# A change to a kernel

A Trainium2 kernel in raw Bass. Each change is traced through the code before it is run; then its result is given, and at the end why.

## The inputs

From the reference program:

~~~python
D_MODEL = 1024
BATCH = 1
SEQ = 256
DEPTH = 2
GRID_W = 64
CTX_LEN = 256
HEAD_DIM = 64
ATTN_HEADS = 8
KV_HEADS = 2
Q_PER_KV = ATTN_HEADS // KV_HEADS
ATTN_WIDTH = ATTN_HEADS * HEAD_DIM
KV_WIDTH = KV_HEADS * HEAD_DIM
WINDOW = 128
BLOCK = 128
FOURIER_GROUPS = 4
FOURIER_GROUP_DIM = 64
FOURIER_WIDTH = FOURIER_GROUPS * FOURIER_GROUP_DIM
CONV_GROUPS = 4
CONV_WIDTH = 256
CONV_TAPS = 3
MIX_WIDTH = ATTN_WIDTH + FOURIER_WIDTH + CONV_WIDTH
PROJ_SIZES = (ATTN_WIDTH, KV_WIDTH, KV_WIDTH, ATTN_WIDTH,
              FOURIER_WIDTH, FOURIER_WIDTH,
              CONV_WIDTH, CONV_WIDTH, CONV_WIDTH, CONV_WIDTH)
PROJ_WIDTH = 2 * ATTN_WIDTH + 2 * KV_WIDTH + 2 * FOURIER_WIDTH + 4 * CONV_WIDTH
ROPE_FREQS = HEAD_DIM // 4
ROPE_BASE = 10000.0
NORM_EPS = 1e-6
N_EVEN = (DEPTH + 1) // 2
N_ODD = DEPTH // 2
N_MOD = 9
D_FF = 2816
EPS = 1e-6
DA_HEADS = 4
DA_HD = 64
DA_VD = 2 * DA_HD
ML_HEADS = 4
ML_QK = 64
ML_V = 128
ML_CONV = 3
GLA_HEADS = 4
GLA_K = 128
CHUNK = 64
def setup_inputs(seed=0):
    out = dict(first_inputs(seed))
    for name, value in second_inputs(seed + 1).items():
        if name != "x":
            out[name + "_2"] = value
    return out
def setup_inputs(seed=0):
    import zlib
    import numpy as np
    out = dict(_drawn_inputs(seed))
    spreads = {}
    factors = {'b_mod': 3.092,
     'sink': 21.561,
     'conv_b': 8.0,
     'mlstm_conv_b_2': 3.831,
     'mlstm_norm_g_2': 3.322}
    for name, (base, spread) in spreads.items():
        noise = np.random.default_rng([zlib.crc32(name.encode()), seed]).standard_normal(out[name].shape)
        drawn = base * np.exp(spread * noise) if base else spread * noise
        out[name] = jnp.asarray(drawn.astype(out[name].dtype))
    for name, factor in factors.items():
        out[name] = (out[name] * factor).astype(out[name].dtype)
    return out
~~~

## The kernel

This version passes the check below. Parts that the changes do not touch are left out, as marked.

~~~python
import math
from contextlib import ExitStack
import numpy as np
import concourse.bass as bass
from concourse import mybir
F32 = mybir.dt.float32
U32 = mybir.dt.uint32
F32R = mybir.dt.float32r
ALU = mybir.AluOpType
ACT = mybir.ActivationFunctionType
AX = mybir.AxisListType
P = 128
D = 1024
KC = D // P
SEQ = 256
CTX = 256
NT = SEQ + CTX
TT = NT // P
DEPTH = 2
# ... lines 20 to 36 left out
RING = 4
# ... lines 38 to 40 left out
SEG = 256
# ... lines 42 to 51 left out
        axis, half, f = (p % 64) // 32, (p % 32) // 16, p % 16
# ... lines 53 to 94 left out
class Phase:
    def __init__(self, kind, rises, **kw):
        self.kind, self.rises, self.kw, self.start = kind, rises, kw, {}
    def at(self, name, k=0):
        return self.start.get(name, 0) + k
def gemm_rises(n, per, evac, fed, sumsq):
    r = {"unit_done": n * per, "w_hi": n * per - (0 if fed else LEAD)}
    r["w_ready"] = r["w_hi"]
    for j in range(4):
        r[f"bank_free{j}"] = len(range(j // 2, n, 2)) if evac == "tok" else len(range(j, n, 4))
    if evac == "swiglu":
        r["g_hi_ready"] = r["g_ready"] = n // 2
    if sumsq == "y":
        r["sq_ready"] = n
    elif sumsq:
        r.update({"sq_ready": n, "sq_used": n - 1, "sums_clear": 1})
    return r
HALF_NORM = {"ms_sum": 1, "rms_ready": 1, "diag_ready": 1, "rstd_ready": 1}
HALF_H = {"t_ready": KC, "hi_ready": KC, "h_ready": KC}
OUT_ORDER = (4, 5, 6, 7, 0, 1, 2, 3)
def plan():
# ... lines 116 to 121 stand in the diff
        for name, count in (rises or {}).items():
# ... lines 123 to 135 stand in the diff
        add("squares", {"sq_ready": KC, "sq_used": KC - 1, "sums_clear": 1}, nt=nt)
    def norm(mode, nt, n=0, **kw):
        r = {"ms_sum": 1, "rms_ready": 1, "diag_ready": nt // SEQ, "rstd_ready": nt // SEQ}
        if mode == "pre":
            r.update({"t_ready": KC, "hi_ready": KC, "h_ready": KC})
        else:
            r["normed"] = KC * (nt // SEQ)
        add("norm", r, mode=mode, nt=nt, n=n, **kw)
    def feed():
        add("feed", {"w_hi": LEAD, "w_ready": LEAD})
    out_rises = {"hi_ready": KC, "h_ready": KC, "w_hi": LEAD, "w_ready": LEAD}
    queue = [dict(block=b, l=l, seg0=0, segs=(3, 9)[b] * D // SEG) for b in range(2) for l in range(DEPTH)]
    def mod(segs):
        m = dict(queue[0])
        queue[0]["seg0"] += segs
        add("mod", {"mod_rows": segs, "mod_cols": segs, "mod_sum0": segs // 2, "mod_sum1": segs // 2,
                    "mod_kept": segs}, host=None, n=segs, **m)
    def modvec(block, l, parts=(0,), which=(0, 1)):
        add("modvec", {"mod_ready": 1}, block=block, l=l, parts=parts, which=which)
    add("setup", {"rows_T": 1, "rows_sb": 1, "s_ready": 2})
    add("load", {"tokens_T": 8, **{f"bank_free{b}": 1 for b in range(8)}})
    squares(NT)
    for l in range(DEPTH):
        both = l < DEPTH - 1
        nt = NT if both else SEQ
        if l == 0:
            mod(2 * D // SEG)
# ... lines 163 to 165 left out
            norm("pre", NT, block=0, l=l, n=0)
            gemm(("w_in", l), 0, 4, "copy", dst=0, hper=2)
            gemm(("w_in", l), 512, 4, "copy", dst=4, hper=2)
            gemm(("w_in", l), 1024, 6, "copy", dst=8, hper=4)
            add("gates", {"gates_done": 1}, nt=nt)
            gemm(("w_in", l), 1792, 8, "copy", dst=14, fed=False, hper=4)
            modvec(0, 0, (1,))
            modvec(0, 1, (0,))
# ... lines 174 to 182 stand in the diff
                 rises={"hi_ready": 2, "h_ready": 4})
            gemm(("w_in", l), 512, 2, "copy", dst=4)
            gemm(("w_in", l), 2304, 4, "copy", tok=(0, nt), dst=18, fed=False)
            modvec(0, 1, (1,))
            modvec(1, 0, (0,), (0,))
        tiles = TT if both else 2
        na, sets = 8 * tiles, tiles // 2
        add("mix1", {"v_T": 1, "v_sb": 1, "k_swapped": 1, "roped": 1, "gates_done": 1, "scores_ready": na, "negmax_ready": na,
                     "probs_raw": na, "probsT_done": na, "probsT_sb": na, "pv_done": na, "sink_args": tiles, "sink_exp": tiles,
                     "att_kept": tiles, "att_T": 4, "att_gated": 4, "dft1": 2 * sets, "dft1_sb": 2 * sets, "dft2": 2, "dft2_sb": 2,
                     "dft3": 2, "dft3_gated": 2, "conv_done": 1, **({} if both else {"ctx2_T": 4, "ctx2_sb": 4}), **out_rises}, l=l, both=both)
# ... lines 194 to 201 stand in the diff
            gemm(("w_out", l), 512, 4, "post", tok=(0, nt), dst=4, l=l, sumsq="y", order=OUT_ORDER, clear=False, adds=3, extra="pre_ctx2", norm=(2, 0),
                 first=1, done=(2, 0, 0), rises={"sq_used": 3, "t_ready": 6, "hi_ready": 8, "h_ready": 8})
            add("mask", {})
    for l in range(DEPTH):
        last = l == DEPTH - 1
        if l:
            modvec(1, l, (0, 1, 2))
        def ffn(i, nt, hpers):
            w = ("ffn_w_in_2", l, i)
            if (l, i) == (0, 0):
                add("head", {"unit_done": 4, "w_hi": 4, "w_ready": 4, "c_done": 2, **{f"bank_free{b}": 1 for b in range(4)}, "ms_sum": 2, "rms_ready": 2,
                             "diag_ready": 2, "rstd_ready": 2, "added": 4, "presq": 4, "pre_added": 2, **HALF_H,
                             "sg_half": 4, "gh_hi": 4, "g_half": 2, "g_ready": 2}, w=w)
            else:
                norm("pre", nt, block=1, l=l, n=2 * i)
            for half in range(2):
                if (l, i, half) == (0, 0, 0):
                    gemm(w, 2 * P, 2 * FH - 4, "swiglu", tok=(0, nt), dst=2, hper=hpers[0])
                    modvec(1, 0, (0,), (1,))
                else:
                    gemm(w, half * FH * P, 2 * FH, "swiglu", tok=(0, nt), dst=0, hper=hpers[2 * half])
# ... lines 223 to 271 left out
def build_program(nc, t, const, out):
    phases, total = plan()
    seen = {}
    with ExitStack() as stack:
# ... lines 276 to 286 left out
        def over(name, base, at, shape, dt=F32):
# ... lines 288 to 290 left out
        big3 = big[:, :].rearrange("p (c n) -> p c n", n=NT)
# ... lines 292 to 306 left out
        w_hi = over("w_hi", "scr", 0, [P, RING, KC, P], F32R)
# ... lines 308 to 318 left out
        ps = stack.enter_context(nc.psum_tensor("ps", [P, 8, BANK], F32))
# ... lines 320 to 326 left out
        presq = work[:, 2048:4096].rearrange("p (s n) -> p s n", n=NT)
# ... lines 328 to 341 left out
        def S(name):
            if name not in sems:
                sems[name] = stack.enter_context(nc.semaphore(name))
            return sems[name]
# ... lines 346 to 371 left out
        def weight(key):
            w = t[key[0]]
            for i in key[1:]:
                w = w[i]
            return w
        def evacuated(eng, p):
            for b in range(8):
                if p.at(f"bank_free{b}"):
                    eng.wait_ge(S(f"bank_free{b}"), p.at(f"bank_free{b}"))
# ... lines 381 to 383 left out
        def turns(eng, n, step, peel=False):
# ... lines 385 to 398 left out
        def hosted(p, j, js):
# ... lines 400 to 418 left out
        def sp_setup(eng, p):
            vectors(eng, rows1, ROWS1)
            eng.dma_start(ident, const[:, 0:P]).then_inc(S("rows_in"), 16)
            for i, n in enumerate(("x", "ctx")):
                eng.dma_start(xstage[:, 2 * i:2 * i + 2, :], t[n].rearrange("(a p) d -> p a d", p=P)).then_inc(S("tokens_in"), 16)
            eng.wait_ge(S("zeroed"), ZEROED)
            first = next(q for q in phases if q.kind == "mod")
# ... lines 426 to 453 left out
        def sp_segment(eng, p, i, per_turn, x):
            m = p.kw["host"] or p.kw
            blk, l = m["block"], m["l"]
            w = (t["w_mod"], t["ada_w_2"])[blk][l].rearrange("(k p) n -> p k n", p=P)
            b = (t["b_mod"], t["ada_b_2"])[blk]
            par = x % 2
            cols = bass.ds((i * per_turn + (m["seg0"] + x)) * SEG, SEG)
            before = p.at(f"mod_sum{par}") + x // 2
            if before or not isinstance(i, int):
                eng.wait_ge(S(f"mod_sum{par}"), i * (per_turn // 2) + before)
            eng.dma_start(modw[:, par], w[:, :, cols]).then_inc(mod_full[par], 16)
            eng.dma_start(modb[0:2, par, :], b[l:l + 1, cols].broadcast_to([2, SEG])).then_inc(mod_full[par], 16)
        def sp_mod(eng, p):
            for i, _ in pairs(eng, p.kw["n"]):
                if isinstance(i, int):
# ... lines 469 to 492 stand in the diff
            k = p.kw
            w, ks, u0, per, step = weight(k["w"]), k["ks"], p.at("unit_done"), k["per"], k["step"]
            w3 = w.rearrange("(k p) n -> p k n", p=P)
            if u0 == first_deep:
                eng.wait_ge(S("mod_rows"), total["mod_rows"])
            for i, js, _ in turns(eng, k["n"], step):
                for j in js:
                    for s in range(per):
                        u = u0 + j * per + s
                        slot, full, _, again = arrival(u)
                        if u >= STAGE:
                            eng.wait_ge(S("w_ready"), i * (step * per) + (u - again + 1))
# ... lines 505 to 507 left out
                        elif k["evac"] == "tok":
                            col = i * (4 * P) + (k["col0"] + (2 * j + s) * P)
                        else:
                            col = i * (4 * P) + (k["col0"] + j * P)
                            first = k["row0"] + sum(ks[:s])
                            rows = slice(first, first + ks[s])
# ... lines 514 to 517 left out
        def sp_store(eng, p):
# ... lines 519 to 533 left out
        def pe_load(eng, p):
            eng.wait_ge(S("tokens_in"), 32)
# ... lines 536 to 540 left out
        def pe_rows(eng, p, i, per_turn, x, rounds):
            m = p.kw["host"] or p.kw
            par = x % 2
            eng.wait_ge(mod_full[par], i * (16 * per_turn) + (16 * p.at("mod_rows") + 32 * (x // 2) + 32))
            if p.at(f"mod_sum{par}") + x // 2 or not isinstance(i, int):
                eng.wait_ge(S(f"mod_sum{par}"), i * (per_turn // 2) + (p.at(f"mod_sum{par}") + x // 2))
            for k in range(KC):
                j = k % 4
                last = mm(ps[32 * j:32 * j + 32, 4 + par, 0:SEG], svec[:, m["block"], k, :], modw[:, par, k, :], start=k < 4, stop=k >= 4)
            up(last, "mod_rows", rounds)
        def pe_cols(eng, p, i, per_turn, x, rounds):
            par = x % 2
            eng.wait_ge(S(f"mod_sum{par}"), i * (per_turn // 2) + (p.at(f"mod_sum{par}") + x // 2 + 1))
            if p.at("mod_kept") + x or not isinstance(i, int):
                eng.wait_ge(S("mod_kept"), i * per_turn + (p.at("mod_kept") + x))
            for c in range(2):
                last = tr(ps[:, 6, c * P:(c + 1) * P], modr[:, par, c * P:(c + 1) * P], ident)
            up(last, "mod_cols", rounds)
        def pe_mod(eng, p):
            segs = p.kw["n"]
# ... lines 561 to 567 left out
        def pe_norm(eng, p):
# ... lines 569 to 572 left out
            eng.wait_ge(S("sq_used"), p.at("sq_used"))
            for a in range(nt // P):
                mm(ps[:, 5, a * 64:(a + 1) * 64], sqsum[:, a * P:(a + 1) * P], ones[:, 0:64], start=a == 0, stop=False, skip_group_check=True)
            eng.wait_ge(S("sq_ready"), p.at("sq_ready"))
# ... lines 577 to 580 left out
            for v in range(nt // SEQ):
                eng.wait_ge(S("diag_ready"), p.at("diag_ready", v + 1))
# ... lines 583 to 585 left out
        def pe_half_sums(v, parts, first, final):
            for a in range(2):
                for n, part in enumerate(parts):
                    last = mm(half_sums(v)[:, a * 64:(a + 1) * 64], part[:, a * P:(a + 1) * P], ones[:, 0:64],
                              start=first and a + n == 0, stop=final and n == len(parts) - 1, skip_group_check=True)
            return last
        def pe_post_sums(eng, p, v, used, ready, k):
            eng.wait_ge(S("sq_used"), used)
            pe_half_sums(v, [sqsum[:, v * SEQ:(v + 1) * SEQ]], True, False)
            eng.wait_ge(S("sq_ready"), ready)
            up(pe_half_sums(v, [sq[:, 1, v * SEQ:(v + 1) * SEQ]], False, True), "ms_sum")
        def pe_pre_sums(eng, p, v):
            eng.wait_ge(S("pre_added"), p.at("pre_added", 2))
            pe_half_sums(v, [presq[:, 0, 0:SEQ], presq[:, 0, SEQ:NT]], True, False)
            eng.wait_ge(S("presq"), p.at("presq", 4))
            up(pe_half_sums(v, [presq[:, 3, 0:SEQ], presq[:, 3, SEQ:NT]], False, True), "ms_sum")
        def pe_half_rstd(eng, p, v, k):
            eng.wait_ge(S("diag_ready"), p.at("diag_ready", k))
            up(mm(rstd_of(v), onesPP, diag[:, v * SEQ:(v + 1) * SEQ], start=True, stop=True), "rstd_ready")
        W_X = (("hi", "hi"), ("hi", "lo"), ("lo", "hi"))
        def pe_cross(eng, p):
            u0 = p.at("unit_done")
            w_part, x_part = {"hi": w_hi, "lo": w_lo}, {"hi": h_hi, "lo": h_lo}
            for half in range(2):
# ... lines 610 to 615 stand in the diff
                        for wp, xp in W_X:
# ... lines 617 to 628 stand in the diff
        def pe_head(eng, p):
            u0 = p.at("unit_done")
            w_part, x_part = {"hi": w_hi, "lo": w_lo}, {"hi": h_hi, "lo": h_lo}
            for half in (1, 0):
                cols = slice(half * SEQ, (half + 1) * SEQ)
                for q in range(2):
                    bank = 2 * q + 1 - half
                    eng.wait_ge(S(f"bank_free{bank}"), p.at(f"bank_free{bank}"))
                    if half:
                        eng.wait_ge(S("w_ready"), u0 + 2 * q + 2)
                    for n in range(KC):
                        if q == 0:
                            eng.wait_ge(S("h_ready"), p.at("h_ready", n + 1 - KC * half))
                        for j in range(2):
                            for wp, xp in W_X:
                                last = mm(ps[:, bank, j * SEQ:(j + 1) * SEQ], w_part[wp][:, (u0 + 2 * q + j) % RING, n, :], x_part[xp][:, n, cols],
                                          start=n + j == 0 and wp == xp, stop=n == KC - 1 and wp == "lo", skip_group_check=True)
                        if half and (q, n) == (0, 1):
                            for name in ("mod_sum1", "mod_kept"):
                                eng.wait_ge(S(name), p.at(name))
                            pe_post_sums(eng, p, 0, p.at("sq_used"), p.at("sq_ready"), 1)
                        if half and (q, n) == (0, 4):
                            pe_half_rstd(eng, p, 0, 1)
                    up(last, "c_done") if half else up(last, "unit_done", by=2)
                if half:
                    pe_pre_sums(eng, p, 0)
                    pe_half_rstd(eng, p, 0, 2)
        def pe_extra(eng, p, j):
            what = p.kw["extra"]
            if what == "post_c" and j == 0 or what == "pre_c" and j == 0 and p.kw["first"] == 0:
# ... lines 659 to 664 stand in the diff
                up(pe_half_sums(1, [presq[:, 3, 0:SEQ], presq[:, 3, SEQ:NT]], False, True), "ms_sum")
            if what == "sum_ctx2" and j == 1:
                pe_pre_sums(eng, p, 1)
            if what == "sum_ctx2" and j == 2:
                pe_half_rstd(eng, p, 1, 1)
        def pe_gemm(eng, p):
            k = p.kw
            a, b = k["tok"]
            ks, u0, per, step, evac = k["ks"], p.at("unit_done"), k["per"], k["step"], k["evac"]
            w_part = {"hi": w_hi, "lo": w_lo}
            x_part = {"hi": h_hi, "lo": h_lo} if k["src"] == "h" else {"hi": g_hi, "lo": g_lo}
            x_ready, x_chunks = ("h_ready", KC) if k["src"] == "h" else ("g_ready", FH)
            def weights(i, u):
                eng.wait_ge(S("w_ready"), i * (step * per) + (u + 1))
# ... lines 679 to 681 left out
            def chunk(j, u, c, x, first, final):
                for wp, xp in W_X:
                    last = mm(ps[:, j, 0:b - a], w_part[wp][:, u % RING, c, :], x_part[xp][:, x, a:b],
                              start=first and wp == xp, stop=final and wp == "lo")
                return last
            def product(i, j, rounds):
                for s, kc in enumerate(ks):
                    u = u0 + j * per + s
                    weights(i, u)
                    if s == 0:
                        eng.wait_ge(S(f"bank_free{j}"), p.at(f"bank_free{j}") + i)
# ... lines 693 to 699 left out
            def product_pair(i, rounds):
                for j in range(2):
                    weights(i, u0 + j)
                    eng.wait_ge(S(f"bank_free{j}"), p.at(f"bank_free{j}") + i)
# ... lines 704 to 709 left out
            def token_pair(i, j, rounds):
# ... lines 711 to 714 left out
                for tile in range(TT):
                    bank = 2 * j + tile // 2
                    if tile % 2 == 0:
                        eng.wait_ge(S(f"bank_free{bank}"), p.at(f"bank_free{bank}") + i)
# ... lines 719 to 764 left out
        def act_squares(eng, p):
            nt = p.kw["nt"]
            eng.wait_ge(S("tokens_T"), p.at("tokens_T"))
            for c in range(KC):
                eng.wait_ge(S(f"bank_free{c}"), p.at(f"bank_free{c}"))
                act_square(eng, p, resid[:, c, 0:nt], 0, c, 1)
        def act_square(eng, p, src, i, j, rounds):
            if p.at("sq_used") + j >= 2:
                eng.wait_ge(S("sq_used"), i * 4 + (p.at("sq_used") + j - 1))
            up(act(sq[:, j % 2, 0:src.shape[-1]], src, ACT.Square), "sq_ready", rounds)
        def act_norm(eng, p):
# ... lines 776 to 778 left out
            eng.wait_ge(S("ms_sum"), p.at("ms_sum", 1))
            up(act(rms, ps[:, 5, 0:nt // 2:64], ACT.Sqrt, scale=1.0 / D, bias=epsc[:, :]), "rms_ready")
            if mode == "pre":
                m = 2 * p.kw["block"] + p.kw["l"]
                for c in range(KC):
                    eng.wait_ge(S("t_ready"), p.at("t_ready", c + 1))
                    for v in range(nt // SEQ):
                        sh = modT[m][:, p.kw["n"] * 24 + c, v:v + 1]
                        cols = slice(v * SEQ, (v + 1) * SEQ)
# ... lines 788 to 793 left out
        def act_half_root(eng, p, v, k):
            eng.wait_ge(S("ms_sum"), p.at("ms_sum", k))
# ... lines 796 to 798 left out
        def act_half_high(eng, p, v, c, m, n):
            eng.wait_ge(S("t_ready"), p.at("t_ready", c + 1 - chain_done(p)[0]))
            cols = slice(v * SEQ, (v + 1) * SEQ)
# ... lines 802 to 804 left out
        def act_cross(eng, p):
            l, u0, used = p.kw["l"], p.at("unit_done"), p.at("sq_used")
            def keep(half, k):
                cols = slice(half * SEQ, (half + 1) * SEQ)
                eng.wait_ge(S("unit_done"), u0 + k + 1) if half else eng.wait_ge(S("x_done"), p.at("x_done", k + 1))
                if half == 0:
                    eng.wait_ge(S("sq_used"), used + k - 1)
                elif k >= 2:
                    eng.wait_ge(S("sq_used"), used + k + 2)
                up(act(sq[:, k % 2, cols], ps[:, k, cols], ACT.Square), "sq_ready")
                up(act_post_half(eng, p, l, k, 4 + k, half), f"bank_free{k}")
            def pair_square(n):
                eng.wait_ge(S("added"), p.at("added", n + 1))
# ... lines 818 to 839 left out
        def act_head(eng, p):
# ... lines 841 to 843 left out
            for n in range(4):
                eng.wait_ge(S("added"), p.at("added", n + 1))
# ... lines 846 to 850 left out
            def gate(half, q):
                cols, bank = slice(half * SEQ, (half + 1) * SEQ), 2 * q + 1 - half
                eng.wait_ge(S("c_done"), p.at("c_done", q + 1)) if half else eng.wait_ge(S("unit_done"), u0 + 2 * q + 2)
# ... lines 854 to 861 left out
        def act_extra(eng, p, j):
            what = p.kw["extra"]
            if what == "post_c" and j:
                eng.wait_ge(S("added"), p.at("added", j))
                act_pair_square(eng, p, 1, j - 1)
            if what == "sum_c" and j == 0:
                eng.wait_ge(S("added"), p.at("added"))
# ... lines 869 to 876 left out
        def act_split(eng, u, i=0, turn=0, rounds=1):
            slot, full, arrived, _ = arrival(u, i, turn)
            eng.wait_ge(full, arrived)
            if u >= RING:
                eng.wait_ge(S("unit_done"), i * turn + (u - RING + 1))
            up(act(w_hi[:, u % RING], slot, ACT.Copy), "w_hi", rounds)
        def act_feed(eng, p, units=range(LEAD)):
# ... lines 884 to 887 left out
        def act_presplit(eng, p):
            if p.kw["l"]:
                eng.wait_ge(S("mod_rows"), p.at("mod_rows"))
            w, parts = (wlr, wlr_p) if p.kw["l"] else (wgate, wgate_p)
            eng.wait_ge(S("unit_done"), p.at("unit_done"))
# ... lines 893 to 897 left out
        def act_gemm(eng, p):
# ... lines 899 to 903 left out
            for i, js, rounds in turns(eng, k["n"], step, peel=k["peel"]):
                for j in js:
# ... lines 906 to 916 left out
                    if evac == "swiglu" and j % 2 == 0:
                        eng.wait_ge(S("unit_done"), i * turn + (u0 + j + 1))
                        eng.wait_ge(S(f"bank_free{j + 1}"), p.at(f"bank_free{j + 1}") + i)
                        up(act(sg[:, j // 2, 0:n], ps[:, j, 0:n], ACT.Silu), f"bank_free{j}", rounds)
                    elif evac == "tok":
                        eng.wait_ge(S("unit_done"), i * turn + (u0 + 2 * j + 2))
                        up(act(tok_dst(k, i, j, 0), tok_out(j, 0), ACT.Copy), f"bank_free{2 * j}", rounds)
                    elif evac == "copy" and j % 2 and not k["sumsq"]:
                        eng.wait_ge(S("unit_done"), i * turn + (u0 + j + 1))
                        up(act(gemm_dst(k, i, j, n), ps[:, j, 0:n], ACT.Copy), f"bank_free{j}", rounds)
                    if evac == "post":
                        eng.wait_ge(S("unit_done"), u0 + j + 1)
# ... lines 929 to 932 left out
                    elif k["sumsq"]:
                        eng.wait_ge(S(f"bank_free{j}"), p.at(f"bank_free{j}") + i + 1)
# ... lines 935 to 975 left out
        def dve_rows(eng, p, i, per_turn, x, rounds):
            par = x % 2
            eng.wait_ge(S("mod_rows"), i * per_turn + (p.at("mod_rows") + x + 1))
            up(V.tensor_tensor(modr[:, par, :], ps[:, 4 + par, 0:SEG], modb[:, par, :], ALU.add), f"mod_sum{par}", rounds)
        def dve_cols(eng, p, i, per_turn, x, rounds):
            m = p.kw["host"] or p.kw
            flat = modT[2 * m["block"] + m["l"]][:, :, :].rearrange("p c v -> p (c v)")
            eng.wait_ge(S("mod_cols"), i * per_turn + (p.at("mod_cols") + x + 1))
            groups = ps[:, 6, 0:2 * P].rearrange("p (c j v) -> p c v j", c=2, j=4)[:, :, 0:2, :]
            up(V.reduce_sum(flat[:, bass.ds(i * (4 * per_turn) + 4 * (m["seg0"] + x), 4)].rearrange("p (c v) -> p c v", v=2), groups, AX.X),
               "mod_kept", rounds)
        def dve_mod(eng, p):
            segs = p.kw["n"]
# ... lines 989 to 1013 left out
        def dve_norm(eng, p):
            nt, mode = p.kw["nt"], p.kw["mode"]
            eng.wait_ge(S("rms_ready"), p.at("rms_ready", 1))
# ... lines 1017 to 1025 left out
            def scaled(c):
                if c >= 3:
                    eng.wait_ge(S("h_ready"), p.at("h_ready", c - 2))
                for v, cols in enumerate(halves):
                    if c == 0:
                        eng.wait_ge(S("rstd_ready"), p.at("rstd_ready", v + 1))
# ... lines 1032 to 1047 left out
            for c in range(KC):
                for v, cols in enumerate(halves):
                    if c == 0:
                        eng.wait_ge(S("rstd_ready"), p.at("rstd_ready", v + 1))
# ... lines 1052 to 1054 left out
        def dve_half_diag(eng, p, v, k):
            rms, inv = half_roots(v)
            eng.wait_ge(S("rms_ready"), p.at("rms_ready", k))
# ... lines 1058 to 1060 left out
        def dve_add_pair(eng, p, v, n):
            y, r = (x[:, 2 * n:2 * n + 2, v * SEQ:(v + 1) * SEQ] for x in (big3, resid))
            link(V.tensor_tensor(y, y, rstd_of(v).unsqueeze(1).broadcast_to([P, 2, SEQ]), ALU.mult))
            up(V.tensor_tensor(r, r, y, ALU.add), "added")
        def dve_half_scaled(eng, p, v, c, m, n):
            cols = slice(v * SEQ, (v + 1) * SEQ)
            up(V.scalar_tensor_tensor(tn[:, c % 6, :], resid[:, c, cols], modA[m][:, 2 * n, c, v:v + 1], rstd_of(v), ALU.mult, ALU.mult), "t_ready")
        def dve_half_low(eng, p, v, c, m, n):
            cols = slice(v * SEQ, (v + 1) * SEQ)
            eng.wait_ge(S("hi_ready"), p.at("hi_ready", c + 1 - chain_done(p)[1]))
            up(V.scalar_tensor_tensor(h_lo[:, c, cols], tn[:, c % 6, :], modT[m][:, n * 24 + c, v:v + 1], h_hi[:, c, cols].bitcast(F32),
                                      ALU.add, ALU.subtract), "h_ready")
        def dve_pre_half(eng, p, v, m, n, after_first=None):
            dve_half_scaled(eng, p, v, 0, m, n)
            for c in range(KC):
                if c + 1 < KC:
                    if c >= 5:
                        eng.wait_ge(S("h_ready"), p.at("h_ready", c - 4))
                    dve_half_scaled(eng, p, v, c + 1, m, n)
                dve_half_low(eng, p, v, c, m, n)
                if c == 0 and after_first:
# ... lines 1082 to 1088 stand in the diff
            for n in range(4):
                dve_add_pair(eng, p, 0, n)
            dve_split(eng, u0 + 4)
            dve_split(eng, u0 + 5)
            dve_half_diag(eng, p, 0, 2)
            dve_split(eng, u0 + 6)
            eng.wait_ge(S("rstd_ready"), p.at("rstd_ready", 2))
            eng.wait_ge(S("added"), p.at("added", 4))
            dve_pre_half(eng, p, 0, l + 1, 0, after_first=lambda: dve_half_diag(eng, p, 1, 3))
        def dve_head(eng, p):
            u0 = p.at("unit_done")
            dve_split(eng, u0 + 3)
            dve_half_diag(eng, p, 0, 1)
            for b in range(4):
                eng.wait_ge(S(f"bank_free{b}"), p.at(f"bank_free{b}"))
            eng.wait_ge(S("rstd_ready"), p.at("rstd_ready", 1))
# ... lines 1105 to 1107 left out
            eng.wait_ge(S("rstd_ready"), p.at("rstd_ready", 2))
            eng.wait_ge(S("added"), p.at("added", 4))
            dve_pre_half(eng, p, 0, 2, 0)
            def gated(half, q):
                cols, bank, n = slice(half * SEQ, (half + 1) * SEQ), 2 * q + 1 - half, 2 * (1 - half) + q + 1
                eng.wait_ge(S("sg_half"), p.at("sg_half", n))
                if half == 0:
                    eng.wait_ge(S("unit_done"), u0 + 2 * q + 2)
# ... lines 1116 to 1118 left out
                eng.wait_ge(S(f"bank_free{bank}"), p.at(f"bank_free{bank}", 1))
# ... lines 1120 to 1129 left out
        def dve_extra(eng, p, j):
            what = p.kw["extra"]
            if what == "post_c":
                if j == 0:
                    eng.wait_ge(S("rstd_ready"), p.at("rstd_ready", 1))
# ... lines 1135 to 1137 left out
            if "first" in p.kw:
# ... lines 1139 to 1141 left out
                if t_ == 0:
                    eng.wait_ge(S("rstd_ready"), p.at("rstd_ready", 1))
                    if what == "pre_c":
                        eng.wait_ge(S("added"), p.at("added"))
# ... lines 1146 to 1154 left out
        def dve_split(eng, u, i=0, turn=0, rounds=1):
            eng.wait_ge(S("w_hi"), i * turn + (u + 1))
            up(V.tensor_tensor(w_lo[:, u % RING], arrival(u)[0], w_hi[:, u % RING].bitcast(F32), ALU.subtract), "w_ready", rounds)
        def dve_feed(eng, p, units=range(LEAD)):
# ... lines 1159 to 1167 left out
        def dve_gemm(eng, p):
# ... lines 1169 to 1173 left out
            def evacuate(i, j, rounds):
                if evac == "post" or evac in ("copy", "swiglu") and (j % 2) != (evac == "swiglu"):
                    return
                eng.wait_ge(S("unit_done"), i * turn + (u0 + j * per + per))
                if evac == "swiglu":
                    eng.wait_ge(S(f"bank_free{j - 1}"), p.at(f"bank_free{j - 1}") + i + 1)
                    eng.wait_ge(S("g_ready"), i * 2 + (p.at("g_ready") + j // 2))
                    up(V.tensor_tensor(gt[:, 0:n], sg[:, j // 2, 0:n], ps[:, j, 0:n], ALU.mult), f"bank_free{j}", rounds)
                    cols = bass.ds(i * (2 * NT) + (k["dst"] + j // 2) * NT, n)
                    hi, lo = (g[:, :, :].rearrange("p c n -> p (c n)")[:, cols] for g in (g_hi, g_lo))
                    eng.wait_ge(S(f"bank_free{j}"), p.at(f"bank_free{j}") + i + 1)
# ... lines 1185 to 1187 left out
                elif evac == "resid":
                    gate = modA[2 + k["l"]][:, :, :, :].rearrange("p s c v -> p (s c v)")
                    for v in range(n // SEQ):
                        cols = bass.ds(i * (4 * NT) + j * NT + v * SEQ, SEQ)
# ... lines 1192 to 1217 left out
        def pool_sums(eng, p, n, items, step):
            if p.at("ms_sum"):
                eng.wait_ge(S("ms_sum"), p.at("ms_sum"))
            up(nc.gpsimd.memset(sqsum[:, :], 0.0), "sums_clear")
            eng.wait_ge(S("sums_clear"), p.at("sums_clear", 1))
            for i, js, rounds in turns(eng, items - 1, step):
                for j in js:
                    eng.wait_ge(S("sq_ready"), i * step + (p.at("sq_ready") + j + 1))
                    if p.at("sq_used") + j:
                        eng.wait_ge(S("sq_used"), i * step + (p.at("sq_used") + j))
                    up(nc.gpsimd.tensor_tensor(sqsum[:, 0:n], sqsum[:, 0:n], sq[:, j % 2, 0:n], ALU.add), "sq_used", rounds)
# ... lines 1229 to 1231 left out
        def pool_add_square(eng, p, cols, slot, ready, used):
            eng.wait_ge(S("sq_ready"), ready)
            if used:
                eng.wait_ge(S("sq_used"), used)
            up(nc.gpsimd.tensor_tensor(sqsum[:, cols], sqsum[:, cols], sq[:, slot, cols], ALU.add), "sq_used")
        def pool_pairs(eng, p):
            for n in (1, 2):
                eng.wait_ge(S("presq"), p.at("presq", n + 1))
                if n == 2:
                    eng.wait_ge(S("pre_added"), p.at("pre_added", 1))
                up(nc.gpsimd.tensor_tensor(presq[:, 0, :], presq[:, 0, :], presq[:, n, :], ALU.add), "pre_added")
# ... lines 1243 to 1252 left out
        def pool_gemm(eng, p):
            k = p.kw
            if k["evac"] == "post":
# ... lines 1256 to 1258 left out
                if k["clear"]:
                    eng.wait_ge(S("unit_done"), p.at("unit_done", 1))
                    eng.wait_ge(S("ms_sum"), p.at("ms_sum"))
# ... lines 1262 to 1267 left out
            elif p.kw["sumsq"]:
                eng.wait_ge(S("unit_done"), p.at("unit_done", 1))
# ... lines 1270 to 1281 left out
        def conv3(x, y, taps, w, bias, sets, done=None):
# ... lines 1283 to 1300 left out
        def pe_mix1(eng, p):
# ... lines 1302 to 1309 left out
                    for a in range(2):
                        last = mm(ps[:, 2 * c + s, a * 256:a * 256 + 256], big3[:, 10 + c, s * SEQ + a * P:s * SEQ + a * P + P],
                                  C("dftc"), start=True, stop=True)
                    up(last, "dft1")
            if not p.kw["both"]:
                eng.wait_ge(S("tokens_in"), 64)
# ... lines 1316 to 1322 stand in the diff
            eng.wait_ge(S("v_sb"), p.at("v_sb", 1))
            for c in range(2):
                for s in range(sets):
                    for a in range(2):
                        for part in range(2):
                            last = mm(ps[:, 4 + c, s * SEQ:s * SEQ + SEQ], dftU[:, 2 * c + s, a * 256 + part * P:a * 256 + part * P + P],
# ... lines 1329 to 1380 left out
        def act_gates(eng, p):
            for b in range(4):
                eng.wait_ge(S(f"bank_free{b}"), p.at(f"bank_free{b}"))
# ... lines 1384 to 2064 left out
        def run(eng, stages):
            for p in phases:
                if p.kind in stages:
                    stages[p.kind](eng, p)
        @block.gpsimd
        def _(eng):
# ... lines 2071 to 2077 stand in the diff
                      "mix1": pe_mix1, "rows": pe_rows_of_gates, "decay_gates": pe_decay_gates, "even": pe_even, "odd": pe_odd, "store": pe_store})
        @block.scalar
        def _(eng):
            run(eng, {"setup": act_setup, "cross": act_cross, "head": act_head, "load": act_load, "squares": act_squares, "feed": act_feed, "presplit": act_presplit, "gates": act_gates, "rows": act_rows_of_gates, "decay_gates": act_decay_gates, "norm": act_norm, "gemm": act_gemm,
                      "mix1": act_mix1, "even": act_even, "odd": act_odd, "store": act_store})
        @block.vector
        def _(eng):
            run(eng, {"setup": dve_setup, "cross": dve_cross, "head": dve_head, "constants": dve_constants, "load": dve_load, "feed": dve_feed, "presplit": dve_presplit, "rotary": dve_rotary, "rows": dve_rows_of_gates, "decay_gates": dve_decay_gates, "mod": dve_mod, "modvec": dve_modvec, "norm": dve_norm,
                      "gemm": dve_gemm, "mix1": dve_mix1, "even": dve_even, "odd": dve_odd, "store": dve_store})
    for name, n in total.items():
        assert seen.get(name, 0) == n, (name, seen.get(name, 0), n)
INPUTS = ["x", "c", "ctx", "c_ctx", "w_mod", "b_mod", "g_pre", "g_post", "w_in", "w_out", "sink", "w_fourier", "conv_w",
          "conv_b", "c_2", "ctx_2", "c_ctx_2", "ada_w_2", "ada_b_2", "norm_g_2", "ffn_w_in_2", "ffn_w_out_2",
# ... lines 2091 to 2093 left out
def dram_views(ap):
    v = dict(ap)
    for n in ("x", "ctx", "ctx_2"):
# ... lines 2097 to 2129 left out
~~~

## The check

Each version is built for the chip and then run in the instruction-level simulator with its race detector on. The run must end, and the outputs must be finite and agree with the reference within bounds. A version can fail by a data race, a semaphore race, a deadlock, NaN or inf, wrong values, a read of memory that it has not written, or a refusal by the build. The simulator fills memory that was never written with NaN and refuses most reads of bytes that still belong to an earlier tile.

## Change 1, to the kernel above

~~~diff
--- before.py
+++ after.py
@@ -116,6 +116,13 @@
     ph = []
     def add(kind, rises, **kw):
         ph.append(Phase(kind, rises, **kw))
+    def take(segs):
+        host = dict(queue[0])
+        queue[0]["seg0"] += segs
+        if queue[0]["seg0"] == queue[0]["segs"]:
+            queue.pop(0)
+        assert not queue or queue[0]["seg0"] < queue[0]["segs"]
+        return host, {"mod_rows": segs, "mod_cols": segs, "mod_sum0": segs // 2, "mod_sum1": segs // 2, "mod_kept": segs}
     def gemm(w, col0, n, evac, tok=(0, NT), src="h", ks=(KC,), row0=0, fed=True, peel=False, sumsq=None, hper=0, order=tuple(range(KC)), rises=None, **kw):
         per = 2 if evac == "tok" else len(ks)
         r = gemm_rises(n, per, evac, fed, sumsq)
@@ -123,13 +130,8 @@
             r[name] = r.get(name, 0) + count
         host = None
         if hper:
-            host = dict(queue[0])
-            segs = hper * (n // 4)
-            queue[0]["seg0"] += segs
-            if queue[0]["seg0"] == queue[0]["segs"]:
-                queue.pop(0)
-            assert not queue or queue[0]["seg0"] < queue[0]["segs"]
-            r.update({"mod_rows": segs, "mod_cols": segs, "mod_sum0": segs // 2, "mod_sum1": segs // 2, "mod_kept": segs})
+            host, hosted = take(hper * (n // 4))
+            r.update(hosted)
         add("gemm", r, hper=hper, host=host, order=order, w=w, col0=col0, n=n, evac=evac, tok=tok, src=src, ks=ks,
             per=per, step=2 if evac == "tok" else 4, row0=row0, fed=fed, peel=peel or not fed, sumsq=sumsq, **kw)
     def squares(nt):
@@ -174,9 +176,8 @@
         else:
             gemm(("w_in", l), 0, 4, "copy", tok=(0, nt), dst=0, extra="post_c",
                  rises={"rstd_ready": 1, "added": 4, "presq": 3, "pre_added": 2})
-            gemm(("w_in", l), 768, 4, "copy", tok=(0, nt), dst=6, hper=2, extra="sum_c", rises={"presq": 1, "ms_sum": 1, "rms_ready": 1, "diag_ready": 1})
-            add("fetch", {})
-            gemm(("w_in", l), 1280, 4, "copy", tok=(0, nt), dst=10, hper=2, extra="pre_c", norm=(1, 0), first=0, done=(0, 0, 0),
+            gemm(("w_in", l), 768, 4, "copy", tok=(0, nt), dst=6, extra="sum_c", rises={"presq": 1, "ms_sum": 1, "rms_ready": 1, "diag_ready": 1})
+            gemm(("w_in", l), 1280, 4, "copy", tok=(0, nt), dst=10, extra="pre_c", norm=(1, 0), first=0, done=(0, 0, 0),
                  rises={"rstd_ready": 1, "t_ready": 8, "hi_ready": 6, "h_ready": 4})
             add("gates", {"gates_done": 1}, nt=nt)
             gemm(("w_in", l), 1792, 4, "copy", tok=(0, nt), dst=14, extra="pre_c", norm=(1, 0), first=4, done=(8, 6, 4),
@@ -194,8 +195,9 @@
         if both:
             gemm(("w_out", l), 0, 4, "post", tok=(0, nt), dst=0, l=l, sumsq="y", hper=4, order=OUT_ORDER, clear=True, adds=4,
                  rises={"sq_used": 4, "sums_clear": 1})
-            add("cross", {"unit_done": 4, "w_hi": 4, "w_ready": 4, "x_done": 4, **{f"bank_free{b}": 2 for b in range(4)}, "sq_ready": 8, "sq_used": 6,
-                          "ms_sum": 3, "rms_ready": 3, "diag_ready": 3, "rstd_ready": 2, "added": 4, "presq": 4, "pre_added": 2, **HALF_H}, l=l)
+            host, hosted = take(4)
+            add("cross", {**hosted, "unit_done": 4, "w_hi": 4, "w_ready": 4, "x_done": 4, **{f"bank_free{b}": 2 for b in range(4)}, "sq_ready": 8, "sq_used": 6,
+                          "ms_sum": 3, "rms_ready": 3, "diag_ready": 3, "rstd_ready": 2, "added": 4, "presq": 4, "pre_added": 2, **HALF_H}, l=l, host=host)
         else:
             gemm(("w_out", l), 0, 4, "post", tok=(0, nt), dst=0, l=l, sumsq="y", hper=2, order=OUT_ORDER, clear=True, adds=4, extra="sum_ctx2", norm=(2, 0), first=-3, done=(0, 0, 0),
                  rises={"sq_used": 4, "sums_clear": 1, "ms_sum": 1, "rms_ready": 1, "diag_ready": 1, "rstd_ready": 1, "presq": 4, "pre_added": 2, "t_ready": 2})
@@ -469,24 +471,25 @@
                     continue
                 for x in range(2):
                     sp_segment(eng, p, i, 2, x)
-        def sp_fetch(eng, p):
-            eng.wait_ge(S("added"), p.at("added"))
-            for a in range(2):
-                eng.dma_start(big3[:, 6 + 4 * a:10 + 4 * a, SEQ:NT], t["ctx_2"][a * P:(a + 1) * P, :]
-                              .rearrange("p (c n) -> p c n", n=SEQ)).then_inc(S("tokens_in"), 16)
         def sp_mask(eng, p):
             eng.wait_ge(S("negmax_ready"), p.at("negmax_ready"))
             a, n = CONST_COLS["mmask"]
             eng.dma_start(C("mmask"), const[:, a:a + n]).then_inc(S("consts_in"), 16)
-        def sp_four(eng, p, w, cols):
+        def sp_four(eng, p, w, cols, segments=False):
             w3 = w.rearrange("(k p) n -> p k n", p=P)
             for n, col in enumerate(cols):
                 u = p.at("unit_done", n)
                 slot, full, _, again = arrival(u)
                 eng.wait_ge(S("w_ready"), u - again + 1)
                 eng.dma_start(slot[:, :, :], w3[:, 0:KC, col:col + P]).then_inc(full, 16)
+                if segments:
+                    for x in ((), (0,), (1,), (2, 3))[n]:
+                        sp_segment(eng, p, 0, 4, x)
         def sp_cross(eng, p):
-            sp_four(eng, p, weight(("w_out", p.kw["l"])), [(4 + n) * P for n in range(4)])
+            sp_four(eng, p, weight(("w_out", p.kw["l"])), [(4 + n) * P for n in range(4)], True)
+            for a in range(2):
+                eng.dma_start(big3[:, 8 + 4 * a:12 + 4 * a, SEQ:NT], t["ctx_2"][a * P:(a + 1) * P, :]
+                              .rearrange("p (c n) -> p c n", n=SEQ)).then_inc(S("tokens_in"), 16)
         def sp_head(eng, p):
             sp_four(eng, p, weight(p.kw["w"]), [(n // 2) * P + (n % 2) * D_FF for n in range(4)])
         def sp_gemm(eng, p):
@@ -610,6 +613,7 @@
                 cols = slice(half * SEQ, (half + 1) * SEQ)
                 for k in range(4):
                     if half == 0:
+                        pe_rows(eng, p, 0, 4, k, 1)
                         eng.wait_ge(S("w_ready"), u0 + k + 1)
                     eng.wait_ge(S(f"bank_free{k}"), p.at(f"bank_free{k}", half))
                     for n, c in enumerate(OUT_ORDER):
@@ -617,12 +621,14 @@
                             last = mm(ps[:, k, cols], w_part[wp][:, (u0 + k) % RING, c, :], x_part[xp][:, c, cols],
                                       start=n == 0 and wp == xp, stop=n == KC - 1 and wp == "lo")
                         if half and (k, n) == (0, 3):
-                            for name in ("mod_sum1", "mod_kept"):
-                                eng.wait_ge(S(name), p.at(name))
+                            eng.wait_ge(S("mod_sum1"), p.at("mod_sum1", 2))
+                            eng.wait_ge(S("mod_kept"), p.at("mod_kept", 4))
                             pe_post_sums(eng, p, 0, p.at("sq_used", 3), p.at("sq_ready", 4), 1)
                         if half and (k, n) == (1, 3):
                             pe_half_rstd(eng, p, 0, 1)
                     up(last, "unit_done" if half else "x_done")
+                    if half == 0:
+                        pe_cols(eng, p, 0, 4, k, 1)
             pe_pre_sums(eng, p, 0)
             pe_half_rstd(eng, p, 0, 2)
             pe_post_sums(eng, p, 1, p.at("sq_used", 6), p.at("sq_ready", 8), 3)
@@ -659,6 +665,7 @@
                 eng.wait_ge(S("diag_ready"), p.at("diag_ready"))
                 up(mm(rstd_of(1), onesPP, diag[:, SEQ:NT], start=True, stop=True), "rstd_ready")
             if what == "sum_c" and j == 2:
+                eng.wait_ge(S("added"), p.at("added"))
                 eng.wait_ge(S("pre_added"), p.at("pre_added"))
                 pe_half_sums(1, [presq[:, 0, 0:SEQ], presq[:, 0, SEQ:NT]], True, False)
                 eng.wait_ge(S("presq"), p.at("presq", 1))
@@ -1082,7 +1089,11 @@
                     after_first()
         def dve_cross(eng, p):
             l, u0 = p.kw["l"], p.at("unit_done")
-            dve_split(eng, u0 + 3)
+            for x in range(4):
+                dve_rows(eng, p, 0, 4, x, 1)
+                if x == 0:
+                    dve_split(eng, u0 + 3)
+                dve_cols(eng, p, 0, 4, x, 1)
             dve_half_diag(eng, p, 0, 1)
             eng.wait_ge(S("bank_free3"), p.at("bank_free3", 1))
             eng.wait_ge(S("rstd_ready"), p.at("rstd_ready", 1))
@@ -1316,7 +1327,7 @@
                 for n, bank in enumerate(CTX2_BANK):
                     for c in (2 * n, 2 * n + 1):
                         for a in range(2):
-                            tokens = big3[:, 6 + 4 * a + c // 2, SEQ + (c % 2) * P:SEQ + (c % 2) * P + P]
+                            tokens = big3[:, 8 + 4 * a + c // 2, SEQ + (c % 2) * P:SEQ + (c % 2) * P + P]
                             last = tr(ps[:, bank, (c % 2) * SEQ + a * P:(c % 2) * SEQ + a * P + P], tokens, ident)
                     up(last, "ctx2_T")
             eng.wait_ge(S("dft1_sb"), p.at("dft1_sb", 2 * sets))
@@ -2071,7 +2082,7 @@
             run(eng, {"cross": pool_cross, "head": pool_head, "squares": pool_squares, "gemm": pool_gemm, "mix1": pool_mix1, "even": pool_even, "odd": pool_odd})
         @block.sync
         def _(eng):
-            run(eng, {"setup": sp_setup, "mask": sp_mask, "cross": sp_cross, "head": sp_head, "fetch": sp_fetch, "mod": sp_mod, "gemm": sp_gemm, "store": sp_store})
+            run(eng, {"setup": sp_setup, "mask": sp_mask, "cross": sp_cross, "head": sp_head, "mod": sp_mod, "gemm": sp_gemm, "store": sp_store})
         @block.tensor
         def _(eng):
             run(eng, {"setup": pe_setup, "cross": pe_cross, "head": pe_head, "constants": pe_constants, "load": pe_load, "mod": pe_mod, "norm": pe_norm, "gemm": pe_gemm,
~~~

### Trace

1. The hunks in order.
 - `plan`: `take(segs)` is factored out of `gemm`. It touches the queue and the rises `mod_rows`, `mod_cols`, `mod_sum0/1`, `mod_kept`.
 - l=1 gemms at 768 and 1280 lose `hper=2`, and the `fetch` phase goes.
 - `cross` gains `take(4)` and `host=host`.
 - SP: `sp_fetch` goes. `sp_four` gets `segments`. `sp_cross` issues segments, then the ctx_2 DMAs into `big3` chunks 8..15, columns SEQ:NT (formerly 6..13, after `added`).
 - `pe_cross`: `pe_rows` and `pe_cols` in half 0 (banks 4, 5, 6), with changed offsets on two waits.
 - `pe_extra` "sum_c": an added wait on `added`.
 - `dve_cross`: rows and cols around `dve_split(u0+3)`.
 - `pe_mix1`: the chunk base becomes 8.
 - SP dispatch: `fetch` is dropped.

2. Does `take(4)` trip the queue assert? Block 0 layers hold 3*1024/256 = 12 segments, block 1 layers 36. On the printed lines: `mod` 8, then 2 and 2, giving 12 and a pop. Next 4*(6//4)=4 and 4*(8//4)=8, giving 12 and a pop. Block 1 l=0 then gets 4 from the `w_out` gemm and 4 from `cross`, so seg0=8 of 36. Formerly 2+2 gave the same 8. `modvec(1, 0, (0,), (0,))` comes later, as before, with the same segments taken. Closed, apart from lines 163-165, which are left out and which the diff leaves as they were.

3. Do the increments match the rises? The four trips raise `mod_rows` 4, `mod_cols` 4, `mod_kept` 4; parities 0,1,0,1 raise `mod_sum0` 2 and `mod_sum1` 2. `take(4)` declares exactly these. `p.kw["host"] or p.kw` finds block, l and seg0 in `host`. Gemms with `hper=0` already exist, so `host=None` is a known path. The final `seen == n` assert holds.

4. Are the `mod_full` waits exact? Each segment sends two DMAs, 32 in total, on its parity's semaphore. With base R = `p.at("mod_rows")`, each parity has had 16R. Trip x=0 waits 16R+32, x=2 waits 16R+64. The second segment of a parity is issued only after `eng.wait_ge(S(f"mod_sum{par}"), ...before)` with before = base+1, which `dve_rows(par)` raises after PE consumed the first. The Trainium skill's DMA page warns that two DMAs sharing a semaphore can fill each other's count. Here the two of one segment are awaited together and the next cannot yet be in flight. Closed.

5. Can SP and the engines wait on each other? SP order in cross: W0; W1, seg 0; W2, seg 1; W3, seg 2, seg 3. Seg 0 waits for the earlier `mod_sum0` total, whose last raise is the `w_out` gemm's segment 2. That gemm also splits ahead by LEAD. The first split left to cross is u0+3, so its unit 1 looks at W0, unit 2 at W1, unit 3 at W2. W1 precedes seg 0 and W2 precedes seg 1, so hosted segment 2 needs no load blocked behind seg 0, and segment 3 none behind seg 1, if hosting goes by unit. The interleave of lines 400-418 is left out.

6. Inside cross, first trip: PE `pe_rows(0)` needs seg 0. DVE `dve_rows(0)` raises `mod_sum0`, then `dve_split(u0+3)` waits for `w_hi`, hence W3, which SP issues before seg 2. PE runs the k=0 product (its `w_ready` u0+1 comes from the previous gemm), then `pe_cols(0)`, needing `mod_sum0`. `dve_cols(0)` follows. Middle: `pe_rows(1)` has seg 1; `dve_rows(1)` raises `mod_sum1`, freeing seg 3; seg 2 was freed by `dve_rows(0)`. Last: k=3 needs `w_ready` u0+4 from the split already passed; `pe_cols(3)` needs `mod_kept` +3 from `dve_cols(2)`. ACT's half-0 `keep` waits on `x_done` and Pool's `sq_used`, none needing DVE's new loop. No cycle on the printed lines; the opening of `act_cross` is partly left out.

7. PSUM. Do the mod banks 4 to 6 meet the half sums or rstd? The first such write is at half 1, (k,n)=(0,3), after `mod_sum1` +2 and `mod_kept` +4. `mod_kept` +4 comes from `dve_cols(3)`, which waits for `mod_cols` 4; DVE reached it after all its row reads, and each `dve_cols` waited for PE's later work. Every DVE read of banks 4, 5, 6 is therefore ahead. `pe_rows(2)` reuses bank 4 behind `mod_sum0` +1; `pe_cols(x)` reuses bank 6 behind `mod_kept` +x. `modr[par]` is rewritten by `dve_rows(2)` after `dve_cols(0)` had `mod_cols` 1, so PE's transpose had finished.

8. The 768 gemm lost its hosted traffic and thereby waits. What keeps `pe_half_sums(1, ...)` off a bank DVE still reads for `dve_add_pair(1)`? The new `eng.wait_ge(S("added"), p.at("added"))` covers all four adds of the post_c gemm, each raised by the second op after the multiply that reads `rstd_of(1)`; the earlier `rstd_of(0)` reads sit before them on DVE and their results were consumed through `h_ready`. The adds lie in the preceding phase, so DVE does not need PE's later j to raise them. In pre_c, the rstd matmul waits for `diag_ready`, after ACT's root read the sums.

9. The ctx_2 DMA, formerly behind `added`. Does it overwrite live data? Post outputs y lie in chunks 0..7 (`2 * n:2 * n + 2`, n up to 3; `4 + k` up to 7), so 8..15 avoid them, where the old 6 and 7 did not. Layer 0's mix data lived in 8..15 over NT. SP has by then passed seg 3's `mod_sum1` wait, which follows `dve_rows(1)`, which follows `pe_rows(1)`, issued by PE after the whole `w_out` gemm and one cross product over all 8 chunks. Those needed every `h_ready` of mix1, hence its gated outputs. Ordered for readers that feed the outputs.

10. Who touches 8..15, SEQ:NT, before the read? The l=1 gemms with dst 6, 10, 14 use `tok=(0, nt)` with nt=256, columns 0..255. The full-width gemm has dst=4 and n=2, chunks 4 and 5. `pe_mix1` waits `tokens_in` 64 = 32+32 and reads `8 + 4 * a + c // 2`: a=0 gives 8..11, a=1 gives 12..15, the written slots. Mix1's own early writes in l=1 are left out; chunks 14 and 15 are the only newly occupied ones.

11. Where do `modw`, `modb` and `modr` lie? Their allocation is left out. `sp_gemm` waits for the `mod_rows` total only at `first_deep`, which suggests staging shares `modw` later; the `w_out` l=1 segments still come after cross.

12. Weighing: nothing certain was found. The riskiest new access is the ctx_2 write into chunks 8..15 without `added`; it is closed by seg 3's `mod_sum1` wait and by the y chunks ending at 7. What remains is unseen overlays and the unseen hosted interleave. The forecast is a pass.

Verdict before the run: it passes the check (chance of passing: 80 in 100).

### Result

The version passed the check. It also gave the right result on a Trainium2 chip.

## Why change 1 passed

A near version failed with a data race:

~~~text
PsumBankConflict: PSUM bank conflict (core 0): PE WRITE(ps) and the earlier DVE READ(ps) both use PSUM bank 7, partitions 0-31, and nothing orders them: the earlier instruction is DVE instruction #320 and engine PE is only synchronized with DVE instructions through #319.
Prior Instruction I-14986 : DVE TensorTensor out=[dt.float32@big_50_set+3328:[[12288, 128], [512, 2], [1, 256]]] in=[dt.float32@big_50_set+3328:[[12288, 128], [512, 2], [1, 256]], dt.float32@ps_set+3584:[[4096, 128], [0, 2], [1, 256]]] op=AluOpType.mult  update:S[dve_chain]++1
[cut]
~~~

From that version to this one:

~~~diff
--- before.py
+++ after.py
@@ -666,4 +666,5 @@
                 up(mm(rstd_of(1), onesPP, diag[:, SEQ:NT], start=True, stop=True), "rstd_ready")
             if what == "sum_c" and j == 2:
+                eng.wait_ge(S("added"), p.at("added"))
                 eng.wait_ge(S("pre_added"), p.at("pre_added"))
                 pe_half_sums(1, [presq[:, 0, 0:SEQ], presq[:, 0, SEQ:NT]], True, False)
~~~

The delicate place is the `sum_c` branch of `pe_extra`. At j == 2, `pe_half_sums(1, ...)` writes to the PSUM bank that DVE may still be reading as `rstd_of(1)` in `dve_add_pair`.

In the near version's message, DVE #320 reads at `ps_set+3584` = 7*512, so bank 7, and writes `big_50_set+3328` = 6*512+256. That is chunk 6, second half: the multiply of pair n = 3, v = 1. The message, as cut here, names the PE write's bank but shows no PE instruction; it is likely the first matmul of these sums, since the versions differ only there.

Without the added line, PE's guard is `pre_added`. It covers the three pairs of `post_c` (`"presq": 3`), which fits "synchronized with DVE instructions through #319". The fourth pair's square is awaited through `presq` only after the first matmuls.

`eng.wait_ge(S("added"), p.at("added"))` covers all four adds of `post_c`, and each add follows its multiply by `link`. In the earlier kernel the hosted `mod_sum`/`mod_kept` waits of `hper=2` likely gave this order; their placement is left out.

The rule comes from the message, and the Trainium skill's PSUM page agrees: two engines on one bank and quadrant need an order.

The trace in hindsight. Step 8 decided it: it asked what holds `pe_half_sums(1, ...)` off the bank read by `dve_add_pair(1)` and closed it with the added wait. Step 6's remark that ACT's half-0 waits do not need DVE's new loop is false: the `x_done` of k = 1 comes after `pe_cols(0)`, which waits for the `mod_sum0` that `dve_rows(0)` raises; its conclusion of no cycle stands, as the run ended. Step 12's ranking of "The riskiest new access" is not borne out: the known failure lies at the sums of step 8, not at the ctx_2 write. Step 5 rests on left-out hosting lines and an unprinted LEAD, steps 2, 6, 10 and 11 partly on left-out lines. The passes settle those doubts for this program: no deadlock in `cross`, no clobbered ctx_2 chunk.

To carry over. When a phase loses hosted work, list the waits that left with it, and check that each matmul writing to a PSUM bank still waits for the last DVE read of it; a wait covering three of four pairs is not enough.
